# A change to a kernel

A Trainium2 kernel in Tile. Each change is traced through the code before it is run; then its result is given, and at the end why.

## The inputs

From the reference program:

~~~python
D_MODEL = 1024
BATCH = 1
SEQ = 1024
DEPTH = 1
MEM_LEN = 256
SSM_WIDTH = D_MODEL // 2
SSM_GROUP = 16
SSM_GROUPS = SSM_WIDTH // SSM_GROUP
SSM_STATE = 64
SSM_LOG_STEP_MIN = math.log(1e-3)
SSM_LOG_STEP_MAX = math.log(1e-1)
GLA_WIDTH = D_MODEL - SSM_WIDTH
GLA_HEADS = 4
GLA_DV = GLA_WIDTH // GLA_HEADS
GLA_DK = GLA_DV // 2
GLA_KEY_WIDTH = GLA_HEADS * GLA_DK
GLA_GATE_RANK = 16
GLA_TAU = 16.0
GLA_CHUNK = 16
MIX_WIDTH = SSM_WIDTH + GLA_WIDTH
IN_COLS = SSM_WIDTH + 2 * GLA_KEY_WIDTH + 2 * GLA_WIDTH + GLA_GATE_RANK
MEM_HEADS = 4
MEM_HEAD_DIM = D_MODEL // MEM_HEADS
D_FF = 4 * D_MODEL
DN_ALPHA = (2.0 * DEPTH) ** 0.25
DN_BETA = (8.0 * DEPTH) ** -0.25
LN_EPS = 1e-5
kernel_name = "hybrid_s5_gla_memxattn_deepnorm"
~~~

The reference program's inputs, by name, type and shape:

~~~text
x: float32 [1, 1024, 1024]
mem: float32 [1, 256, 1024]
emb_ln_g: float32 [1024]
emb_ln_b: float32 [1024]
mem_ln_g: float32 [1024]
mem_ln_b: float32 [1024]
w_in: float32 [1, 1024, 2064]
ssm_lam_re: float32 [1, 32, 64]
ssm_lam_im: float32 [1, 32, 64]
ssm_log_step: float32 [1, 32]
ssm_b_re: float32 [1, 32, 64, 16]
ssm_b_im: float32 [1, 32, 64, 16]
ssm_c_re: float32 [1, 32, 16, 64]
ssm_c_im: float32 [1, 32, 16, 64]
ssm_d: float32 [1, 32, 16]
w_glu: float32 [1, 512, 512]
b_glu: float32 [1, 512]
w_gate_up: float32 [1, 16, 256]
b_gate: float32 [1, 256]
gla_norm_g: float32 [1, 512]
w_out: float32 [1, 1024, 1024]
ln1_g: float32 [1, 1024]
ln1_b: float32 [1, 1024]
w_mq: float32 [1, 1024, 1024]
w_mkv: float32 [1, 1024, 2048]
w_mo: float32 [1, 1024, 1024]
ln2_g: float32 [1, 1024]
ln2_b: float32 [1, 1024]
w_ff1: float32 [1, 1024, 4096]
w_ff2: float32 [1, 4096, 1024]
ln3_g: float32 [1, 1024]
ln3_b: float32 [1, 1024]
~~~

## The kernel

This version passes the check below. Parts that the changes do not touch are left out, as marked.

~~~python
from contextlib import ExitStack
import concourse.bass as bass
import concourse.tile as tile
from concourse import mybir
from concourse._compat import with_exitstack
F32 = mybir.dt.float32
F32R = mybir.dt.float32r
I32 = mybir.dt.int32
U8 = mybir.dt.uint8
AF = mybir.ActivationFunctionType
ALU = mybir.AluOpType
AX = mybir.AxisListType
PSUM = bass.MemoryType.PSUM
DRAM = bass.MemoryType.DRAM
P = 128
D = 1024
SEQ = 1024
NT = SEQ // P
MEM = 256
NG = 32
NJ = NG // 2
SH = 16
T = 8
EPS = 1e-5
ALPHA = 2.0 ** 0.25
TAU = 16.0
LEVELS = (1, 2, 4, 8, 16, 32, 64)
MAGIC = 12582912.0
FP = 30
FA = 5
FB = 5
FT = 4
LIGHT = True
GA = 8
GB = 2.3
GC = 5
@with_exitstack
def hybrid_layer(
    ctx: ExitStack,
    tc: tile.TileContext,
    x, mem, emb_ln_g, emb_ln_b, mem_ln_g, mem_ln_b, w_in,
    ssm_lam_re, ssm_lam_im, ssm_log_step, ssm_b_re, ssm_b_im, ssm_c_re, ssm_c_im, ssm_d,
    w_glu, b_glu, w_gate_up, b_gate, gla_norm_g, w_out, ln1_g, ln1_b,
    w_mq, w_mkv, w_mo, ln2_g, ln2_b, w_ff1, w_ff2, ln3_g, ln3_b,
    out,
):
    nc = tc.nc
    V = nc.vector
    A = nc.scalar
    G = nc.gpsimd
    PE = nc.tensor
    x, mem, out = x[0], mem[0], out[0]
    w_in, w_glu, w_gate_up, w_out = w_in[0], w_glu[0], w_gate_up[0], w_out[0]
    w_mq, w_mkv, w_mo, w_ff1, w_ff2 = w_mq[0], w_mkv[0], w_mo[0], w_ff1[0], w_ff2[0]
    dram = ctx.enter_context(tc.tile_pool(name="dram", bufs=1, space=DRAM))
    h0_d = dram.tile([SEQ, D], F32, name="h0_d")
    u_d = dram.tile([512, T, P], F32, name="u_d")
    y_d = dram.tile([512, T, P], F32, name="y_d")
    gk_d = dram.tile([P, 2, SEQ], F32, name="gk_d")
    v_d = dram.tile([SEQ, 512], F32, name="v_d")
    sr_d = dram.tile([SEQ, 512], F32, name="sr_d")
    a_d = dram.tile([D, D], F32, name="a_d")
    vw_d = dram.tile([D, D], F32, name="vw_d")
    taps_d = dram.tile([NJ // 2, SH, 2, 2, 2 * P], F32, name="taps_d")
    const = ctx.enter_context(tc.tile_pool(name="const", bufs=1))
    small = ctx.enter_context(tc.tile_pool(name="small", bufs=4))
    rowp = ctx.enter_context(tc.tile_pool(name="rowp", bufs=1))
    rawp = ctx.enter_context(tc.tile_pool(name="rawp", bufs=4))
    wp = ctx.enter_context(tc.tile_pool(name="wp", bufs=5))
    arena = ctx.enter_context(tc.tile_pool(name="arena", bufs=9))
    stage = ctx.enter_context(tc.tile_pool(name="stage", bufs=2))
    psp = ctx.enter_context(tc.tile_pool(name="psp", bufs=2, space=PSUM))
    def slot(name, shape, dtype=F32):
        return arena.tile(shape, dtype, tag="s", name=name)
    def bank(tag="d", shape=(P, 512)):
        return psp.tile(list(shape), F32, tag=tag, bufs={"d": 3, "s": 3, "g": 2}[tag], name="ps_" + tag)
    def ts(e, o, i, s1, s2=None, op0=ALU.mult, op1=None):
        if s2 is None:
            e.tensor_scalar(out=o, in0=i, scalar1=s1, scalar2=None, op0=op0)
        else:
            e.tensor_scalar(out=o, in0=i, scalar1=s1, scalar2=s2, op0=op0, op1=op1)
    def tt(e, o, a, b, op):
        e.tensor_tensor(out=o, in0=a, in1=b, op=op)
    def stt(e, o, a, s, b, op0, op1):
        e.scalar_tensor_tensor(out=o, in0=a, scalar=s, in1=b, op0=op0, op1=op1)
    def act(o, i, f=AF.Copy, **kw):
        A.activation(out=o, in_=i, func=f, **kw)
    def split(hi, lo, src, scale=None, e=nc.vector):
        if scale is None:
            act(hi, src)
            tt(e, lo, src, hi.bitcast(F32), ALU.subtract)
        else:
            act(hi, src, scale=scale)
            stt(V, lo, src, scale, hi.bitcast(F32), ALU.mult, ALU.subtract)
    P3 = ((0, 0), (0, 1), (1, 0))
    def mm3(o, lhs, rhs, first, last):
        for n, (i, j) in enumerate(P3):
            PE.matmul(o, lhs(i), rhs(j), start=first and n == 0, stop=last and n == 2)
    def rsqrt(e, y, v, t):
        ts(e, y.bitcast(I32), v.bitcast(I32), -0.5, 1597463007.0, ALU.mult, ALU.add)
        for _ in range(3):
            stt(e, t, y, -0.5, y, ALU.mult, ALU.mult)
            tt(e, t, t, v, ALU.mult)
            stt(e, y, t, 1.5, y, ALU.add, ALU.mult)
    def rsqrt1(y, v, eps, t):
        vh, w = t[:, 0:1], t[:, 1:2]
        ts(V, vh, v, eps, -0.5, ALU.add, ALU.mult)
        ts(V, y.bitcast(I32), vh.bitcast(I32), -0.5, 1597463007.0 - 2.0 ** 30 - 2.0 ** 22, ALU.mult, ALU.add)
        for _ in range(3):
            stt(V, w, y, vh, y, ALU.mult, ALU.mult)
            stt(V, y, w, 1.5, y, ALU.add, ALU.mult)
    ident = const.tile([P, P], F32, name="ident")
    G.memset(ident, 0.0)
    G.affine_select(out=ident, in_=ident, compare_op=ALU.not_equal, fill=1.0, base=0,
                    pattern=[[-1, P]], channel_multiplier=1)
    def weight(src, shape, e=nc.vector):
        raw = rawp.tile(shape, F32, tag="raw", name="raw")
        nc.sync.dma_start(out=raw, in_=src)
        hl = wp.tile([P, 2] + list(shape[1:]), F32R, tag="w", name="hl")
        split(hl[:, 0], hl[:, 1], raw, e=e)
        return hl
    def wcols(src, k0, c0, e=nc.vector):
        return weight(src[k0 * P:(k0 + 2) * P, c0:c0 + 512].rearrange("(k p) n -> p k n", p=P), [P, 2, 512], e)
    def ln_rows(g, b):
        r = rowp.tile([P, 2, D], F32, tag="row", name="row")
        for i, v in enumerate((g, b)):
            if len(v.shape) == 1:
                v = v.rearrange("(o n) -> o n", o=1)
            nc.sync.dma_start(out=r[:, i, :], in_=v.to_broadcast([P, D]))
        return r
    def layer_norm(xt, rows, light=False):
        st = small.tile([P, 2, 6], F32, tag="st", name="st")
        mv = small.tile([P, 2], F32, tag="mv", name="mv")
        tq = small.tile([P, 4], F32, tag="tq", name="tq")
        for i in range(2):
            V.bn_stats(out=st[:, i, :], in_=xt[:, i * 512:(i + 1) * 512])
        V.bn_aggr(out=mv, in_=st)
        rsqrt1(tq[:, 0:1], mv[:, 1:2], EPS, tq[:, 1:3])
        lo_, hi_ = slice(0, 512), slice(512, D)
        if light:
            stt(V, xt[:, lo_], xt[:, lo_], mv[:, 0:1], rows[:, 0, lo_], ALU.subtract, ALU.mult)
            stt(V, tq[:, 3:4], mv[:, 0:1], -1.0, tq[:, 0:1], ALU.mult, ALU.mult)
            act(xt[:, hi_], xt[:, hi_], AF.Identity, scale=tq[:, 0:1], bias=tq[:, 3:4])
            tt(G, xt[:, hi_], xt[:, hi_], rows[:, 0, hi_], ALU.mult)
        else:
            stt(V, xt, xt, mv[:, 0:1], rows[:, 0, :], ALU.subtract, ALU.mult)
            act(xt[:, hi_], xt[:, hi_], scale=tq[:, 0:1])
        stt(V, xt[:, lo_], xt[:, lo_], tq[:, 0:1], rows[:, 1, lo_], ALU.mult, ALU.add)
        tt(G, xt[:, hi_], xt[:, hi_], rows[:, 1, hi_], ALU.add)
    def transposes(src_ap, dst):
        for b in range(2):
            pt = bank("s", (P, 4, P))
            for j in range(4):
                PE.transpose(pt[:, j, :], src_ap(4 * b + j), ident)
            hi, lo = dst(b)
            split(hi, lo, pt)
    mrow = slot("mrow", [P, 4, D])
    mnT = slot("mnT", [P, 2, 8, MEM], F32R)
    prm_s = slot("prm", [P, 4096])
    onerow = const.tile([1, P], F32, name="onerow")
    G.memset(onerow, 1.0)
    vecs = [prm_s[0:1, 0:D]]
    def spread(dst, src):
        for n in range(2):
            ps = bank("d")
            PE.matmul(ps, onerow, src[:, n * 512:(n + 1) * 512], start=True, stop=True)
            act(dst[:, n * 512:(n + 1) * 512], ps)
    for mt in range(2):
        nc.sync.dma_start(out=mrow[:, 2 + mt, :], in_=mem[mt * P:(mt + 1) * P, :])
        if mt == 0:
            nc.sync.dma_start(out=vecs[0], in_=mem_ln_b.rearrange("(o n) -> o n", o=1))
            nc.sync.dma_start(out=mrow[:, 0, :], in_=mem_ln_g.rearrange("(o n) -> o n", o=1).to_broadcast([P, D]))
    spread(mrow[:, 1, :], vecs[0])
    for mt in range(2):
        xm = mrow[:, 2 + mt, :]
        layer_norm(xm, mrow)
        transposes(lambda k: xm[:, k * P:(k + 1) * P],
                   lambda b: tuple(mnT[:, hl, 4 * b:4 * b + 4, mt * P:(mt + 1) * P] for hl in range(2)))
    def h0(k, hl):
        return h0T[k // 4][hl][:, k % 4, :]
    class Filler:
        def __init__(self, *streams):
            self.streams = list(streams)
        def __iter__(self):
            for z in self.streams:
                yield from z
        def run(self, us=1e9):
            while us > 0 and self.streams:
                c = next(self.streams[0], None)
                if c is None:
                    self.streams.pop(0)
                else:
                    us -= c
    def alternate(*streams):
        streams = [(iter(z), n) for z, n in streams]
        while streams:
            for z in list(streams):
                for _ in range(z[1]):
                    c = next(z[0], None)
                    if c is None:
                        streams.remove(z)
                        break
                    yield c
    def mem_w(c0):
        return [weight(w_mkv[kk * 512:(kk + 1) * 512, c0:c0 + 256].rearrange("(k p) n -> p k n", p=P), [P, 4, 256], G)
                for kk in range(2)]
    def mem_proj(ws):
        ps = bank("d", (P, 2, MEM))
        for dk in range(2):
            for k in range(8):
                mm3(ps[:, dk, :], lambda i: ws[k // 4][:, i, k % 4, dk * P:(dk + 1) * P],
                    lambda j: mnT[:, j, k, :], k == 0, k == 7)
            yield 2.6
        o = stage.tile([P, 2, 2, MEM], F32R, tag="kv", bufs=1, name="kvT")
        split(o[:, 0], o[:, 1], ps)
        return o
    def mem_load(h):
        ws = mem_w(h * 256)
        raws = []
        for ch in range(2):
            raw = rawp.tile([P, 4, 256], F32, tag="raw", name="wq")
            nc.sync.dma_start(out=raw, in_=w_mq[ch * 512:(ch + 1) * 512, h * 256:(h + 1) * 256]
                              .rearrange("(k p) n -> p k n", p=P))
            raws.append(raw)
        return ws, raws
    def mem_wqT(raw, tag):
        wq = wp.tile([P, 2, 2, 512], F32R, tag="w", name="wqT")
        for dk in range(2):
            ps = bank(tag, (P, 4, P))
            for ck in range(4):
                PE.transpose(ps[:, ck, :], raw[:, ck, dk * P:(dk + 1) * P], ident)
            split(wq[:, 0, dk, :], wq[:, 1, dk, :], ps.rearrange("p a c -> p (a c)"))
        return wq
    def mem_stream(heads, tag):
        nxt = mem_load(heads[0])
        yield 0
        for h in heads:
# ... lines 238 to 244 left out
            for r0 in range(0, D, 256):
                ps = bank("d", (P, 2, MEM))
                for c in range(2):
                    ck = r0 // P + c
                    for dk in range(2):
                        mm3(ps[:, c, :], lambda i: wq[ck // 4][:, i, dk, ck % 4 * P:(ck % 4 + 1) * P],
                            lambda j: kT[:, j, dk, :], dk == 0, dk == 1)
                st = stage.tile([P, 2, MEM], F32, tag="rt", bufs=3, name="ast")
                act(st, ps)
                nc.scalar.dma_start(out=a_d[r0:r0 + 256, h * 256:(h + 1) * 256].rearrange("(c p) m -> p c m", p=P),
                                  in_=st)
                yield 1.3
            wo = [weight(w_mo[h * 256:(h + 1) * 256, n * 512:(n + 1) * 512].rearrange("(k p) n -> p k n", p=P),
                         [P, 2, 512], G) for n in range(2)]
            vT = yield from mem_proj(ws)
# ... lines 260 to 262 left out
            for n in range(2):
                for mt in range(2):
                    ps = bank()
                    for dk in range(2):
                        mm3(ps, lambda i: vT[:, i, dk, mt * P:(mt + 1) * P], lambda j: wo[n][:, j, dk, :],
                            dk == 0, dk == 1)
                    st = stage.tile([P, 512], F32, tag="rt", bufs=3, name="vst")
                    act(st, ps)
                    r0 = h * 256 + mt * P
                    nc.scalar.dma_start(out=vw_d[r0:r0 + P, n * 512:(n + 1) * 512], in_=st)
                    yield 1.3
    def z_block(w, tok, t, epi):
        po = bank()
        for k in range(8):
            mm3(po, lambda i: tok(h0(k, i), t), lambda j: w[k // 2][:, j, k % 2, :], k == 0, k == 7)
        epi(t, po)
    def z_tm(w, tok, epi):
        for t in range(NT):
            z_block(w, tok, t, epi)
    def tok_block(ap, t):
        return ap[:, t * P:(t + 1) * P]
    def tok_stride(ap, t):
        return ap.rearrange("p (c t) -> p t c", t=T)[:, t, :]
    def load_x(th):
        for i in range(4):
            tk = th * 4 + i
            nc.sync.dma_start(out=xs[th][:, i, :], in_=x[tk * P:(tk + 1) * P, :])
    fill = Filler(mem_stream([0], "g"))
    fill.run(6)
    xs = [slot("xs0", [P, 4, D])]
    load_x(0)
    fill.run(0.5)
    rows = ln_rows(emb_ln_g, emb_ln_b)
    fill.run(3.5)
    h0T = [[slot(f"h0T{kh}{hl}", [P, 4, SEQ], F32R) for hl in range(2)] for kh in range(2)]
    fill.run()
    xs.append(slot("xs1", [P, 4, D]))
    load_x(1)
    wr = [wcols(w_in, 2 * kp, 1536, G if kp % 2 else V) for kp in range(4)]
    ng = prm_s[:, 2944:3456]
    nc.sync.dma_start(out=ng, in_=gla_norm_g.to_broadcast([P, 512]))
    ts(G, ng, ng, 0.5)
    srs = []
    def r_epi(t, po):
        th_ = stage.tile([P, 512], F32, tag="rt", bufs=3, name="rt")
        act(th_, po, AF.Tanh, scale=0.5)
        if srs:
            srs.pop()()
        stt(V, th_, th_, 1.0, po, ALU.add, ALU.mult)
        tt(G if t < NT - 2 else V, th_, th_, ng, ALU.mult)
        srs.append(lambda: nc.scalar.dma_start(out=sr_d[t * P:(t + 1) * P, :], in_=th_))
    def embed(tk):
        xt = xs[tk // 4][:, tk % 4, :]
        layer_norm(xt, rows, LIGHT)
        transposes(lambda k: xt[:, k * P:(k + 1) * P],
                   lambda b: tuple(h0T[b][hl][:, :, tk * P:(tk + 1) * P] for hl in range(2)))
        nc.scalar.dma_start(out=h0_d[tk * P:(tk + 1) * P, :], in_=xt)
    for tk in range(3):
        embed(tk)
        if tk:
            z_block(wr, tok_block, tk - 1, r_epi)
    mask = const.tile([P, 5, 64], U8, name="mask")
    mk = prm_s[:, 1792:1792 + 5 * P].rearrange("p (a t) -> p a t", a=5)
    ii, jj, xf, gt, ge = (mk[:, i, :] for i in range(5))
    ii, jj = ii.bitcast(I32), jj.bitcast(I32)
    G.iota(ii, pattern=[[1, P]], base=0, channel_multiplier=0)
    G.iota(jj, pattern=[[0, P]], base=0, channel_multiplier=1)
    tt(V, gt, ii, jj, ALU.is_gt)
    tt(V, ii, ii, jj, ALU.bitwise_xor)
    tt(V, xf, ii, gt, ALU.mult)
    def right(ap, s, two):
        return ap.rearrange("p (n w s) -> p n w s", w=2, s=s)[:, :, two, :]
    for li, s in enumerate(LEVELS[:5]):
        ts(V, ge, xf, float(s), op0=ALU.is_ge)
        stt(V, mask[:, li, :].rearrange("p (n s) -> p n s", s=s), right(xf, s, 1), float(2 * s),
            right(ge, s, 1), ALU.is_lt, ALU.mult)
    scr = prm_s[:, 0:1024].rearrange("p (a j) -> p a j", j=NJ)
    scr_n = [0]
    def pt(n=1):
        i = scr_n[0]
        scr_n[0] += n
        return scr[:, i, :] if n == 1 else scr[:, i:i + n, :]
    e = V
    pm = stage.tile([P, P], F32, tag="cn", name="pm")
    lst = const.tile([P, 2], F32, name="lst")
    G.memset(pm, 0.0)
    nc.sync.dma_start(out=pm[0:16, :], in_=ssm_lam_re[0].rearrange("(j g) p -> j (g p)", g=2))
    nc.sync.dma_start(out=pm[32:48, :], in_=ssm_lam_im[0].rearrange("(j g) p -> j (g p)", g=2))
    nc.sync.dma_start(out=lst[64:80, :], in_=ssm_log_step[0].rearrange("(j g) -> j g", g=2))
    G.tensor_copy(out=pm[64:80, :].rearrange("j (g p) -> j g p", g=2),
                  in_=lst[64:80, :].unsqueeze(2).to_broadcast([16, 2, 64]))
    pps = bank("g")
    PE.transpose(pps[:, 0:P], pm, ident)
    prm = pt(6)
    V.tensor_copy(prm.rearrange("p a j -> p (a j)"), pps[:, 0:96])
    lr, li, ls = prm[:, 0, :], prm[:, 2, :], prm[:, 4, :]
    cps = bank("g", (P, 4, P))
    for ri, c in enumerate((ssm_c_re, ssm_c_im)):
        for jh in range(2):
            cn = stage.tile([P, P], F32, tag="cn", name="cn")
            for g in range(2):
                nc.sync.dma_start(out=cn[:, g * 64:(g + 1) * 64],
                                  in_=c[0].rearrange("(j g) h p -> g j h p", g=2)[g, jh * 8:(jh + 1) * 8])
            PE.transpose(cps[:, ri * 2 + jh, :], cn, ident)
    cst = prm_s[:, 2432:2944]
    V.tensor_copy(cst, cps.rearrange("p a b -> p (a b)"))
    for tk in range(3, NT):
        embed(tk)
        z_block(wr, tok_block, tk - 1, r_epi)
    wup = [prm_s[0:32, z:z + P] for z in (2304, 3968)]
    for a in range(2):
        for r in range(2):
            nc.sync.dma_start(out=wup[a][16 * r:16 * r + 16, :], in_=w_gate_up[:, a * P:(a + 1) * P])
    bgate = const.tile([P, 2], F32, name="bgate")
    nc.sync.dma_start(out=bgate, in_=b_gate.rearrange("o (t p) -> p (o t)", p=P))
    wg_raw = stage.tile([P, 8, 16], F32, tag="cn", name="wg_raw")
    nc.sync.dma_start(out=wg_raw, in_=w_in[:, 2048:2064].rearrange("(k p) n -> p k n", p=P))
    wg = wp.tile([P, 8, 32], F32R, tag="w", name="wg")
    split(wg[:, :, 0:16], wg[:, :, 16:32], wg_raw)
    glr = [prm_s[0:32, z:z + 512] for z in (1792, 3456)]
    for th in range(2):
        po = bank()
        for k in range(8):
            for j in range(2):
                PE.matmul(po[0:32, :], wg[:, k, :], h0(k, j)[:, th * 512:(th + 1) * 512],
                          start=k == 0 and j == 0, stop=k == 7 and j == 1)
        act(glr[th], po[0:32])
    z_block(wr, tok_block, NT - 1, r_epi)
    srs.pop()()
    def gate(th, a):
        po = bank("s")
        PE.matmul(po, wup[a], glr[th], start=True, stop=True)
        t1, t2 = (stage.tile([P, 512], F32, tag="rt", bufs=3, name="gst") for _ in range(2))
        act(t1, po, AF.Abs, bias=bgate[:, a:a + 1])
        act(t1, t1, AF.Exp, scale=-1.0)
        act(t1, t1, AF.Ln, bias=1.0)
        ts(V, t2, po, bgate[:, a:a + 1], 0.0, ALU.add, ALU.min)
        tt(V, t2, t2, t1, ALU.subtract)
        nc.sync.dma_start(out=gk_d[:, a, th * 512:(th + 1) * 512], in_=t2)
    gates = [(th, a) for th in range(2) for a in range(2)]
    par = rowp.tile([P, 2176], F32, tag="row", name="par")
    par_n = [0]
    def keep(*dims):
        n = 1
        for d in dims:
            n *= d
        o = par_n[0]
        par_n[0] += n
        names = "abcd"[:len(dims)]
        return par[:, o:o + n].rearrange("p (" + " ".join(names) + ") -> p " + " ".join(names),
                                         **dict(zip(names, dims)))
    C2 = keep(2, NJ, SH)
    V.tensor_copy(C2.rearrange("p r j h -> p (r j h)"), cst)
    Dt, e2 = keep(NJ), keep(SH)
    for gl in range(2):
        pr_ = slice(64 * gl, 64 * gl + SH)
        nc.sync.dma_start(out=Dt[pr_], in_=ssm_d[0].rearrange("(j g) h -> g h j", g=2)[gl])
        G.tensor_copy(out=e2[pr_], in_=ident[pr_, pr_])
    LOG2E, LN2H, LN2L = 1.4426950408889634, 0.693359375, -2.12194440e-4
    etmp = [pt() for _ in range(6)]
    def exp_parts(z):
        zc, n, r, em, sc, kk = etmp
        ex, ex1 = pt(), pt()
        ts(e, zc, z, 88.0, -90.0, ALU.min, ALU.max)
        ts(e, n, zc, LOG2E, MAGIC, ALU.mult, ALU.add)
        ts(e, n, n, MAGIC, op0=ALU.subtract)
        stt(e, r, n, -LN2H, zc, ALU.mult, ALU.add)
        stt(e, r, n, -LN2L, r, ALU.mult, ALU.add)
        ts(e, em, r, 1.0 / 5040)
        for c in (1.0 / 720, 1.0 / 120, 1.0 / 24, 1.0 / 6, 0.5, 1.0):
            stt(e, em, em, c, r, ALU.add, ALU.mult)
        ts(e, kk, n, 127.0, 0.0, ALU.add, ALU.max)
        ts(e, sc.bitcast(I32), kk, 8388608.0)
        stt(e, ex, em, 1.0, sc, ALU.add, ALU.mult)
        tt(e, em, em, sc, ALU.mult)
        stt(e, ex1, sc, -1.0, em, ALU.add, ALU.add)
        return ex, ex1
    def cmul(e, o_re, o_im, a_re, a_im, b_re, b_im, t):
        tt(e, o_re, a_re, b_re, ALU.mult)
        tt(e, t, a_im, b_im, ALU.mult)
        tt(e, o_re, o_re, t, ALU.subtract)
        tt(e, o_im, a_re, b_im, ALU.mult)
        tt(e, t, a_im, b_re, ALU.mult)
        tt(e, o_im, o_im, t, ALU.add)
    step, _ = exp_parts(ls)
    zre, zim = pt(), pt()
    tt(e, zre, lr, step, ALU.mult)
    tt(e, zim, li, step, ALU.mult)
    mag, mag1 = exp_parts(zre)
    kk, hh, x2, sn, cm1, cs = (pt() for _ in range(6))
    ts(e, kk, zim, 0.15915494309189535, MAGIC, ALU.mult, ALU.add)
    ts(e, kk, kk, MAGIC, op0=ALU.subtract)
    src = zim
    for c in (6.28125, 0.0019350051879882812, 3.0199159819e-07):
        stt(e, hh, kk, -c, src, ALU.mult, ALU.add)
        src = hh
    ts(e, hh, hh, 0.5)
    tt(e, x2, hh, hh, ALU.mult)
    f = [1.0]
    for i in range(1, 18):
        f.append(f[-1] * i)
    ts(e, sn, x2, -1.0 / f[15])
    for i, sg in ((13, 1), (11, -1), (9, 1), (7, -1), (5, 1), (3, -1)):
        stt(e, sn, sn, sg / f[i], x2, ALU.add, ALU.mult)
    stt(e, sn, sn, 1.0, hh, ALU.add, ALU.mult)
    ts(e, cs, x2, 1.0 / f[16])
    for i, sg in ((14, -1), (12, 1), (10, -1), (8, 1), (6, -1), (4, 1), (2, -1)):
        stt(e, cs, cs, sg / f[i], x2, ALU.add, ALU.mult)
    ts(e, cs, cs, 1.0, op0=ALU.add)
    stt(e, cm1, sn, -2.0, sn, ALU.mult, ALU.mult)
    stt(e, sn, sn, 2.0, cs, ALU.mult, ALU.mult)
    ts(e, cs, cm1, 1.0, op0=ALU.add)
    pw = keep(2, 9, NJ)
    tw = pt(4)
# ... lines 477 to 481 left out
    while n < 8:
        bc = [pw[:, r, n, :].unsqueeze(1).to_broadcast([P, n, NJ]) for r in range(2)]
        cmul(e, pw[:, 0, n + 1:2 * n + 1, :], pw[:, 1, n + 1:2 * n + 1, :],
             pw[:, 0, 1:n + 1, :], pw[:, 1, 1:n + 1, :], bc[0], bc[1], tw[:, 0:n, :])
# ... lines 486 to 498 left out
    for Et, cnt in ((E0, 16), (E1, 8)):
# ... lines 500 to 502 left out
        while n < cnt:
            bc = [z.unsqueeze(1).to_broadcast([P, n, NJ]) for z in (pr, pi_)]
            cmul(e, Et[:, 0, n:2 * n, :], Et[:, 1, n:2 * n, :], Et[:, 0, 0:n, :], Et[:, 1, 0:n, :],
                 bc[0], bc[1], te[:, 0:n, :])
            o = (pt(), pt())
            cmul(e, o[0], o[1], pr, pi_, pr, pi_, tw[:, 0, :])
            pr, pi_ = o
            n *= 2
    nre, den, fre, fim = (pt() for _ in range(4))
    tt(e, nre, mag1, cs, ALU.mult)
    tt(e, nre, nre, cm1, ALU.add)
    tt(e, den, lr, lr, ALU.mult)
    tt(e, fre, li, li, ALU.mult)
    tt(e, den, den, fre, ALU.add)
    V.reciprocal(den, den)
    aim = pw[:, 1, 1, :]
    tt(e, fre, nre, lr, ALU.mult)
    tt(e, hh, aim, li, ALU.mult)
    tt(e, fre, fre, hh, ALU.add)
    tt(e, fre, fre, den, ALU.mult)
    tt(e, fim, aim, lr, ALU.mult)
    tt(e, hh, nre, li, ALU.mult)
    tt(e, fim, fim, hh, ALU.subtract)
    tt(e, fim, fim, den, ALU.mult)
    Bb = keep(2, NJ, SH)
    b2 = prm_s[:, 1024:1792].rearrange("p (r j h) -> p r j h", r=3, j=NJ)
    for ri, b in enumerate((ssm_b_re, ssm_b_im)):
        nc.sync.dma_start(out=b2[:, ri], in_=b[0].rearrange("(j g) p h -> (g p) j h", g=2))
    cmul(G, Bb[:, 0], Bb[:, 1], b2[:, 0], b2[:, 1], fre.unsqueeze(2).to_broadcast([P, NJ, SH]),
         fim.unsqueeze(2).to_broadcast([P, NJ, SH]), b2[:, 2])
    NB = 2
    class Batch:
        def __init__(self, bt):
            self.bt = bt
            sa = slot("s5", [P, 4096])
            def region(o, pat, **kw):
                n = 1
                for v in kw.values():
                    n *= v
                return sa[:, o:o + n].rearrange(pat, **kw)
            self.uT = region(0, "p (g c) -> p g c", g=2 * NB, c=P)
            self.Mt = region(512, "p (g j n) -> p g j n", j=NB, g=2, n=P)
            self.Wt = region(1024, "p (r j n) -> p r j n", r=2, j=NB, n=P)
            self.wtmp = region(1536, "p (r j n) -> p r j n", r=2, j=NB, n=P)
            self.Sz = region(1024, "p (g j c) -> p g j c", j=NB, g=2, c=P)
            self.rot = region(2048, "p (r j c) -> p r j c", r=2, j=NB, c=P)
            self.rs = region(2560, "p (r j c) -> p r j c", r=2, j=NB, c=P)
            self.Vt = region(3072, "p (g j t h) -> p g j t h", g=2, j=NB, t=9, h=SH)
            self.tmp = region(3648, "p (j c) -> p j c", j=NB, c=P)
            self.tmp9 = [region(z, "p (j t h) -> p j t h", j=NB, t=9, h=SH) for z in (2560, 3648)]
            self.Bz = region(3936, "p (g j h) -> p g j h", g=2, j=NB, h=SH)
    rows2 = [slice(0, 64), slice(64, 128)]
    def s5_t0(b):
        j0 = b.bt * NB
        js = slice(j0, j0 + NB)
        shp = [P, NB, T, SH]
        p_ = [pw[:, r, 0:8, js].rearrange("p t j -> p j t")[:, :, ::-1].unsqueeze(3).to_broadcast(shp) for r in range(2)]
        q_ = [Bb[:, r, js, :].unsqueeze(2).to_broadcast(shp) for r in range(2)]
        w_ = [b.wtmp[:, r].rearrange("p j (t h) -> p j t h", t=T) for r in range(2)]
        t_ = [b.rs[:, r].rearrange("p j (t h) -> p j t h", t=T) for r in range(2)]
        for e, r in ((V, 0), (G, 1)):
# ... lines 564 to 566 left out
        shp9 = [P, NB, 9, SH]
        p_ = [pw[:, r, :, js].rearrange("p t j -> p j t").unsqueeze(3).to_broadcast(shp9) for r in range(2)]
        q_ = [C2[:, r, js, :].unsqueeze(2).to_broadcast(shp9) for r in range(2)]
        for r in range(2):
            tt(V, b.tmp9[0], q_[0], p_[r], ALU.mult)
            tt(G, b.tmp9[1], q_[1], p_[1 - r], ALU.mult)
            for gl in range(2):
                o, t0, t1 = (z.rearrange("p j t h -> p (j t h)")
                             for z in (b.Vt[rows2[r], gl], b.tmp9[0][rows2[gl]], b.tmp9[1][rows2[gl]]))
                if r:
                    stt(V, o, t0, -1.0, t1, ALU.mult, ALU.subtract)
                else:
                    tt(V, o, t0, t1, ALU.subtract)
                G.tensor_copy(out=b.Bz[rows2[r], gl], in_=Bb[rows2[gl], r, js, :])
        shc = [P, NB, 8, 16]
        ea = [E1[:, r, :, js].rearrange("p a j -> p j a").unsqueeze(3).to_broadcast(shc) for r in range(2)]
        eb = [E0[:, r, :, js].rearrange("p a j -> p j a").unsqueeze(2).to_broadcast(shc) for r in range(2)]
        rv = [b.rot[:, r].rearrange("p j (a b) -> p j a b", a=8) for r in range(2)]
        cmul(G, rv[0], rv[1], ea[0], ea[1], eb[0], eb[1], b.tmp.rearrange("p j (a b) -> p j a b", a=8))
    def s5_t1(b):
        wps = bank("g", (P, 2 * NB, P))
        for r in range(2):
            for j in range(NB):
                PE.transpose(wps[:, r * NB + j, :], b.wtmp[:, r, j, :], ident)
        act(b.Wt.rearrange("p r j n -> p (r j n)"), wps.rearrange("p a n -> p (a n)"))
    def s5_t2(b):
        j0 = b.bt * NB
        tps = bank("g", (P, NB, P))
        taps = b.rs.rearrange("p r j c -> p (r j c)").rearrange("p (j n) -> p j n", j=NB)
        G.memset(taps[0:80, :, 0:P], 0.0)
        for gl in range(2):
            pr_ = slice(64 * gl, 64 * gl + SH)
            for j in range(NB):
                PE.matmul(tps[pr_, j, :], b.Bz[:, gl, j, :], b.Vt[:, gl, j, 0:8, :].rearrange("p t h -> p (t h)"),
                          start=True, stop=True)
            act(taps[pr_, :, P:2 * P], tps[pr_])
            for j in range(NB):
# ... lines 604 to 606 left out
        for gl in range(2):
            nc.sync.dma_start(out=td[:, gl], in_=taps[64 * gl:64 * gl + SH])
        for t in range(T):
            nc.sync.dma_start(out=b.Mt[t * SH:(t + 1) * SH].rearrange("h g j n -> h (g j) n"),
                              in_=td.rearrange("h g j n -> h (g j) n")[:, :, P - t * SH:2 * P - t * SH])
    def s5_m1(b):
        for g in range(2 * NB):
            r0 = (2 * b.bt * NB + g) * SH
            nc.sync.dma_start(out=b.uT[:, g, :], in_=u_d[r0:r0 + SH].rearrange("h t c -> t h c"))
    def s5_m2(b):
        js = slice(b.bt * NB, b.bt * NB + NB)
        rs, rot, tmp, Sz = b.rs, b.rot, b.tmp, b.Sz
        bps = bank("s", (P, 2, NB, P))
        for j in range(NB):
            for gl in range(2):
                for r in range(2):
                    PE.matmul(bps[gl * 64:gl * 64 + 64, r, j, :], b.Wt[:, r, j, gl * 64:gl * 64 + 64],
                              b.uT[:, 2 * j + gl, :], start=True, stop=True)
        tt(V, rs[:, 0], bps[:, 0], rot[:, 0], ALU.mult)
        tt(V, tmp, bps[:, 1], rot[:, 1], ALU.mult)
# ... lines 627 to 629 left out
        tt(V, rs[:, 1], rs[:, 1], tmp, ALU.subtract)
        act(tmp, m8[:, js].unsqueeze(2).to_broadcast([P, NB, P]))
        G.memset(tmp[:, :, 0:1], 0.0)
        for r in range(2):
# ... lines 634 to 644 left out
    def s5_m3(b):
        yps = bank("s", (P, 2 * NB, P))
        for j in range(NB):
            for gl in range(2):
                g = 2 * j + gl
                PE.matmul(yps[:, g, :], b.Mt[:, gl, j, :], b.uT[:, g, :], start=True, stop=False)
                PE.matmul(yps[:, g, :], b.Vt[:, gl, j, 1:9, :].rearrange("p t h -> p (t h)"), b.Sz[:, gl, j, :],
                          start=False, stop=True)
        gl1 = b.rs.rearrange("p r j c -> p (r j) c")
        act(gl1, yps, AF.Square)
        ts(V, gl1, gl1, 0.044715, 1.0, ALU.mult, ALU.add)
        tt(V, gl1, gl1, yps, ALU.mult)
        act(gl1, gl1, AF.Tanh, scale=0.7978845608028654)
        stt(V, gl1, gl1, 1.0, yps, ALU.add, ALU.mult)
        for g in range(2 * NB):
            r0 = (2 * b.bt * NB + g) * SH
            nc.sync.dma_start(out=y_d[r0:r0 + SH].rearrange("h t c -> t h c"), in_=gl1[:, g, :])
    NBT = NJ // NB
    bat = {}
    def s5(stage_, i):
        if i < NBT:
            if stage_ is s5_t0:
                bat[i] = Batch(i)
            stage_(bat[i])
# ... lines 669 to 672 left out
    def z_fm(w, fo, th):
        po = bank()
        for k in range(8):
            mm3(po, lambda i: w[k // 2][:, i, k % 2, fo * P:(fo + 1) * P],
                lambda j: h0(k, j)[:, th * 512:(th + 1) * 512], k == 0, k == 7)
        return po
    def z_stream():
        wu = [wcols(w_in, 2 * kp, 0) for kp in range(4)]
        yield 0
        wqk = []
        for fo in range(4):
            us = stage.tile([P, T, P], F32, tag="kv", bufs=1, name="us")
# ... lines 685 to 695 left out
        for fo in range(4):
            for th in range(2):
                po = z_fm(wqk, fo, th)
                act(qk[:, fo, th * 512:(th + 1) * 512], po, scale=0.125 if fo < 2 else 1.0)
                if fo == 3:
                    wv += [wcols(w_in, 2 * kp, 1024) for kp in (2 * th, 2 * th + 1)]
                yield 5.1
        for t in range(NT):
            po = bank()
            for k in range(8):
                mm3(po, lambda i: tok_block(h0(k, i), t), lambda j: wv[k // 2][:, j, k % 2, :], k == 0, k == 7)
            vs = stage.tile([P, 512], F32, tag="rt", bufs=3, name="vs")
# ... lines 708 to 736 left out
    dc, o = {}, 0
    for s in LEVELS + (P,):
        w = 2 * SEQ // s
        dc[s] = g1[:, o:o + w].rearrange("p (a t) -> p a t", a=2)
        o += w
    dc_all = g1[:, 0:o]
    nc.sync.dma_start(out=dc[1], in_=gk_d)
    for s in LEVELS:
        pair = dc[s].rearrange("p a (n w) -> p a n w", w=2)
        tt(V, dc[2 * s], pair[:, :, :, 0], pair[:, :, :, 1], ALU.add)
    act(dc_all, dc_all, AF.Exp, scale=1.0 / TAU)
    Y = [slot(f"Y{i}", [P, 4, SEQ]) for i in range(2)]
# ... lines 749 to 751 left out
    bglu = const.tile([P, 4], F32, name="bglu")
    nc.sync.dma_start(out=bglu, in_=b_glu.rearrange("o (k p) -> p (o k)", p=P))
    ts(G, bglu, bglu, 0.5)
    def glu_stream():
        wgl = [wcols(w_glu, 2 * kp, 0) for kp in range(2)]
        for k in range(4):
            nc.sync.dma_start(out=Y[0][:, k, :], in_=y_d[k * P:(k + 1) * P].rearrange("f t c -> f (t c)"))
            split(glu_s[0][:, k, :], glu_s[1][:, k, :], Y[0][:, k, :])
        yield 0
        for fo in range(4):
            for th in range(2):
                cs_ = slice(th * 512, (th + 1) * 512)
                po = bank()
                for k in range(4):
                    mm3(po, lambda i: wgl[k // 2][:, i, k % 2, fo * P:(fo + 1) * P], lambda j: glu_s[j][:, k, cs_],
                        k == 0, k == 3)
                sg = sg_[th]
                act(sg, po, AF.Tanh, scale=0.25, bias=bglu[:, fo:fo + 1])
                stt(V, Y[0][:, fo, cs_], sg, 1.0, Y[0][:, fo, cs_], ALU.add, ALU.mult)
                yield 2.6
    fill = Filler(alternate((glu_stream(), 1), (fill, 1)))
    fill.run(GA)
    rw = rowp.tile([P, 2048], F32, tag="row", name="rw")
    Q = g2.rearrange("p (a h t) -> p a h t", a=2, h=2)
    K = qk[:, 2:4, :]
    Am = g3.rearrange("p (c h t) -> p c h t", c=8, h=4)
    S = rw[:, 0:256].rearrange("p (a v) -> p a v", a=2)
# ... lines 779 to 783 left out
    hrow = [slice(0, 64), slice(64, 128)]
    def pick(ap, s, two):
        return ap.rearrange("p a (n w s) -> p a n w s", w=2, s=s)[:, :, :, two, :]
    def scores(c, s, po):
        for a in range(2):
            xr = Q[:, a, :, c * P:(c + 1) * P].rearrange("p h (n w s) -> p h n w s", w=2, s=s)[:, :, :, 1, :]
            PE.matmul(po[:, 2 * a:2 * a + 2], K[:, a, c * P:(c + 1) * P], xr, start=True, stop=True)
    prod = y1f[:, 0:2048].rearrange("p (a t) -> p a t", a=2)
    ones2 = const.tile([P, 2], F32, name="ones2")
# ... lines 793 to 795 left out
    def diagonal(hb):
# ... lines 797 to 799 left out
        tt(G, prod[:, :, tb], qk[:, 0:2, tb], K[:, :, tb], ALU.mult)
        po = bank("g", (P, 4, 2, 2))
        for c in range(4):
            for a in range(2):
                PE.matmul(po[:, c, a, :], prod[:, a, (4 * hb + c) * P:(4 * hb + c + 1) * P], ones2, start=True, stop=True)
        dg = small.tile([P, 16], F32, tag="dg", bufs=2, name="dg")
        V.tensor_copy(dg, po.rearrange("p c a h -> p (c a h)"))
        tt((G, V)[hb], Am[:, 4 * hb:4 * hb + 4].rearrange("p c h t -> p (c h) t"),
           ident.unsqueeze(1).to_broadcast([P, 16, P]), dg.unsqueeze(2).to_broadcast([P, 16, P]), ALU.mult)
    def level(hb, li, s):
        for cp in range(2 * hb, 2 * hb + 2):
            ps = bank("g", (P, 2, 4, 64))
# ... lines 812 to 833 left out
    for li, s in enumerate(LEVELS):
# ... lines 835 to 837 left out
    class Act:
        def __init__(self, name):
            self.t, self.name = {}, name
        def __call__(self, kh, th):
            if (kh, th) not in self.t:
                self.t[kh, th] = slot(f"{self.name}{kh}{th}", [P, 2, 4, 512], F32R)
            return self.t[kh, th]
        def lhs(self, k, i, t):
            return self(k // 4, t // 4)[:, i, k % 4, (t % 4) * P:(t % 4 + 1) * P]
        def rhs(self, k, j, th):
            return self(k // 4, th)[:, j, k % 4, :]
        def dst(self, t):
            return lambda b: tuple(self(b, t // 4)[:, hl, :, (t % 4) * P:(t % 4 + 1) * P] for hl in range(2))
    v_ = [qk[:, 0, z:z + 512] for z in (0, 512)]
    sr_ = [qk[:, 1, z:z + 512] for z in (0, 512)]
    def gla_load(tk):
        nc.sync.dma_start(out=v_[tk % 2], in_=v_d[tk * P:(tk + 1) * P, :])
        nc.sync.dma_start(out=sr_[tk % 2], in_=sr_d[tk * P:(tk + 1) * P, :])
    def gla_keys(tk):
        kp_ = bank("s", (P, 2, P))
        for a in range(2):
            PE.transpose(kp_[:, a, :], K[:, a, tk * P:(tk + 1) * P], ident)
        act(ktm_[tk % 2].rearrange("p (a d) -> p a d", a=2), kp_)
    def gla_chunk(tk):
# ... lines 862 to 878 left out
        sq = small.tile([P, 12], F32, tag="sq", name="sq")
# ... lines 880 to 886 left out
    def gla_out(tk):
        yp = bank("s", (P, 4, P))
        for h in range(4):
            PE.transpose(yp[:, h, :], on_[tk % 2][:, h * P:(h + 1) * P], ident)
        act(Y[1][:, :, tk * P:(tk + 1) * P], yp)
    ya = Act("y")
    def y_split(kh, th):
        for k in range(4):
            hi, lo = (ya(kh, th)[:, i, k, :] for i in range(2))
            if kh:
                split(hi, lo, Y[1][:, k, th * 512:(th + 1) * 512])
            else:
                hi, lo = (z.rearrange("p (c t) -> p c t", t=T) for z in (hi, lo))
                src = Y[0][:, k, :].rearrange("p (t c) -> p c t", t=T)[:, th * 64:(th + 1) * 64, :]
                split(hi, lo, src, scale=0.25)
    gla_load(0)
    gla_keys(0)
    for tk in range(NT + 1):
# ... lines 905 to 917 left out
    def flush(keep=0):
        while len(late) > keep:
            late.pop(0)()
    def dense(a, wsrc, epi, lag, w=None):
        for n in range(2):
            if n or w is None:
                w = [wcols(wsrc, 2 * kp, n * 512, V if n else G) for kp in range(4)]
            for t in range(NT):
                po = bank()
                for k in range(8):
                    mm3(po, lambda i: a.lhs(k, i, t), lambda j: w[k // 2][:, j, k % 2, :], k == 0, k == 7)
                flush(lag - 1)
                epi(n, t, po)
    R = [slot(f"R{th}", [P, 4, D]) for th in range(2)]
    def res(t):
        return R[t // 4][:, t % 4, :]
    for t in range(NT):
        nc.sync.dma_start(out=res(t), in_=h0_d[t * P:(t + 1) * P, :])
    def post_norm(nxt, rows):
        def epi(n, t, po):
            r = res(t)[:, n * 512:(n + 1) * 512]
            stt(V, r, r, ALPHA, po, ALU.mult, ALU.add)
            if n == 0:
                late.append(lambda: None)
            else:
                layer_norm(res(t), rows)
                late.append(lambda: transposes(lambda k: res(t)[:, k * P:(k + 1) * P], nxt.dst(t)))
        return epi
# ... lines 946 to 948 left out
    def softmax_epi(n, t, po):
        sm = small.tile([P, 3, 2], F32, tag="sm", name="sm")
        V.reduce_max(out=sm[:, 0, :], in_=po.rearrange("p (h m) -> p h m", h=2), axis=AX.X)
        ts(V, sm[:, 0, :], sm[:, 0, :], -1.0 / 16.0)
        pr_ = stage.tile([P, 2, MEM], F32, tag="rt", bufs=3, name="prob")
# ... lines 954 to 958 left out
        def tail():
            pt_ = bank("s", (P, 4, P))
            for b in range(4):
                PE.transpose(pt_[:, b, :], pr_[:, b // 2, (b % 2) * P:(b % 2 + 1) * P], ident)
            hi, lo = pa.dst(t)(n)
            split(hi, lo, pt_)
# ... lines 965 to 969 left out
    NGRP = 16
    def up_begin(g):
        gT = slot("gT", [P, 2, 2, SEQ], F32R)
        w1 = [weight(w_ff1[:, fc * P:(fc + 1) * P].rearrange("(k p) n -> p k n", p=P), [P, 8, P], V if g > 1 else G)
              for fc in (2 * g, 2 * g + 1)]
        return gT, w1
    def up_half(gT, w1, th):
        for f_ in range(2):
            po = bank()
            for k in range(8):
                mm3(po, lambda i: w1[f_][:, i, k, :], lambda j: h2.rhs(k, j, th), k == 0, k == 7)
            rl = stage.tile([P, 512], F32, tag="rt", bufs=3, name="rl")
            act(rl, po, AF.Relu)
            tt(G, rl, rl, rl, ALU.mult)
            split(gT[:, f_, 0, th * 512:(th + 1) * 512], gT[:, f_, 1, th * 512:(th + 1) * 512], rl)
    def down(gs, gTs):
        ws = [weight(w_ff2[fc * P:(fc + 1) * P, :], [P, D]) for g in gs for fc in (2 * g, 2 * g + 1)]
        for t in range(NT):
            st = small.tile([P, 2, 6], F32, tag="st", name="st")
# ... lines 989 to 1002 left out
    def last_norm(t, st):
        mv = small.tile([P, 2], F32, tag="mv", name="mv")
        tq = small.tile([P, 4], F32, tag="tq2", name="tq2")
        V.bn_aggr(out=mv, in_=st)
# ... lines 1007 to 1042 left out
_INS = ['x', 'mem', 'emb_ln_g', 'emb_ln_b', 'mem_ln_g', 'mem_ln_b', 'w_in', 'ssm_lam_re', 'ssm_lam_im',
# ... lines 1044 to 1046 left out
_OUTS = [((1, 1024, 1024), 'float32')]
def kernel(**inputs):
# ... lines 1049 to 1055 left out
    for name in _INS:
# ... lines 1057 to 1060 left out
        args.append(nc.dram_tensor(f"in_{name}_dram", a.shape, _mybir.dt.from_np(a.dtype), kind="ExternalInput").ap())
    for i, (shape, dtype) in enumerate(_OUTS):
        dt = _mybir.dt.from_np(_np.dtype(dtype))
        args.append(nc.dram_tensor(f"out_{i}_dram", shape, dt, kind="ExternalOutput").ap())
# ... lines 1065 to 1070 left out
~~~

## The check

Each version is built for the chip and then run in the instruction-level simulator with its race detector on. The run must end, and the outputs must be finite and agree with the reference within bounds. A version can fail by a data race, a semaphore race, a deadlock, NaN or inf, wrong values, a read of memory that it has not written, or a refusal by the build. The simulator fills memory that was never written with NaN and refuses most reads of bytes that still belong to an earlier tile. Tile gives a tile its slot at its first write; tiles of one tag take their slots in the order in which the code first writes them, while other ready work may be reordered; a deadlock over slots is found when the kernel is built.

## Change 1, to the kernel above

~~~diff
--- before.py
+++ after.py
@@ -30,7 +30,10 @@
 FA = 5
 FB = 5
 FT = 4
-LIGHT = True
+LIGHT = 255
+ACTS = 170
+MODE = 0
+MW = 3
 GA = 8
 GB = 2.3
 GC = 5
@@ -128,13 +131,21 @@
                 v = v.rearrange("(o n) -> o n", o=1)
             nc.sync.dma_start(out=r[:, i, :], in_=v.to_broadcast([P, D]))
         return r
-    def layer_norm(xt, rows, light=False):
-        st = small.tile([P, 2, 6], F32, tag="st", name="st")
+    def layer_norm(xt, rows, light=False, junk=None):
         mv = small.tile([P, 2], F32, tag="mv", name="mv")
         tq = small.tile([P, 4], F32, tag="tq", name="tq")
-        for i in range(2):
-            V.bn_stats(out=st[:, i, :], in_=xt[:, i * 512:(i + 1) * 512])
-        V.bn_aggr(out=mv, in_=st)
+        if junk is None:
+            st = small.tile([P, 2, 6], F32, tag="st", name="st")
+            for i in range(2):
+                V.bn_stats(out=st[:, i, :], in_=xt[:, i * 512:(i + 1) * 512])
+            V.bn_aggr(out=mv, in_=st)
+        else:
+            sm = small.tile([P, 2], F32, tag="sm2", name="sm2")
+            act(junk, xt, AF.Identity, accum_out=sm[:, 0:1])
+            ts(V, sm[:, 0:1], sm[:, 0:1], -1.0 / D)
+            act(junk, xt, AF.Square, bias=sm[:, 0:1], accum_out=sm[:, 1:2])
+            ts(V, mv, sm, -1.0)
+            ts(V, mv[:, 1:2], sm[:, 1:2], 1.0 / D)
         rsqrt1(tq[:, 0:1], mv[:, 1:2], EPS, tq[:, 1:3])
         lo_, hi_ = slice(0, 512), slice(512, D)
         if light:
@@ -157,23 +168,15 @@
     mrow = slot("mrow", [P, 4, D])
     mnT = slot("mnT", [P, 2, 8, MEM], F32R)
     prm_s = slot("prm", [P, 4096])
-    onerow = const.tile([1, P], F32, name="onerow")
-    G.memset(onerow, 1.0)
-    vecs = [prm_s[0:1, 0:D]]
-    def spread(dst, src):
-        for n in range(2):
-            ps = bank("d")
-            PE.matmul(ps, onerow, src[:, n * 512:(n + 1) * 512], start=True, stop=True)
-            act(dst[:, n * 512:(n + 1) * 512], ps)
+    junk = prm_s[:, 1024:2048]
     for mt in range(2):
         nc.sync.dma_start(out=mrow[:, 2 + mt, :], in_=mem[mt * P:(mt + 1) * P, :])
         if mt == 0:
-            nc.sync.dma_start(out=vecs[0], in_=mem_ln_b.rearrange("(o n) -> o n", o=1))
-            nc.sync.dma_start(out=mrow[:, 0, :], in_=mem_ln_g.rearrange("(o n) -> o n", o=1).to_broadcast([P, D]))
-    spread(mrow[:, 1, :], vecs[0])
+            for i, v in enumerate((mem_ln_g, mem_ln_b)):
+                nc.sync.dma_start(out=mrow[:, i, :], in_=v.rearrange("(o n) -> o n", o=1).to_broadcast([P, D]))
     for mt in range(2):
         xm = mrow[:, 2 + mt, :]
-        layer_norm(xm, mrow)
+        layer_norm(xm, mrow, junk=junk if mt else None)
         transposes(lambda k: xm[:, k * P:(k + 1) * P],
                    lambda b: tuple(mnT[:, hl, 4 * b:4 * b + 4, mt * P:(mt + 1) * P] for hl in range(2)))
     def h0(k, hl):
@@ -202,7 +205,7 @@
                         break
                     yield c
     def mem_w(c0):
-        return [weight(w_mkv[kk * 512:(kk + 1) * 512, c0:c0 + 256].rearrange("(k p) n -> p k n", p=P), [P, 4, 256], G)
+        return [weight(w_mkv[kk * 512:(kk + 1) * 512, c0:c0 + 256].rearrange("(k p) n -> p k n", p=P), [P, 4, 256], V if MW >> kk & 1 else G)
                 for kk in range(2)]
     def mem_proj(ws):
         ps = bank("d", (P, 2, MEM))
@@ -313,7 +316,7 @@
         srs.append(lambda: nc.scalar.dma_start(out=sr_d[t * P:(t + 1) * P, :], in_=th_))
     def embed(tk):
         xt = xs[tk // 4][:, tk % 4, :]
-        layer_norm(xt, rows, LIGHT)
+        layer_norm(xt, rows, LIGHT >> tk & 1, junk if ACTS >> tk & 1 else None)
         transposes(lambda k: xt[:, k * P:(k + 1) * P],
                    lambda b: tuple(h0T[b][hl][:, :, tk * P:(tk + 1) * P] for hl in range(2)))
         nc.scalar.dma_start(out=h0_d[tk * P:(tk + 1) * P, :], in_=xt)
@@ -321,21 +324,6 @@
         embed(tk)
         if tk:
             z_block(wr, tok_block, tk - 1, r_epi)
-    mask = const.tile([P, 5, 64], U8, name="mask")
-    mk = prm_s[:, 1792:1792 + 5 * P].rearrange("p (a t) -> p a t", a=5)
-    ii, jj, xf, gt, ge = (mk[:, i, :] for i in range(5))
-    ii, jj = ii.bitcast(I32), jj.bitcast(I32)
-    G.iota(ii, pattern=[[1, P]], base=0, channel_multiplier=0)
-    G.iota(jj, pattern=[[0, P]], base=0, channel_multiplier=1)
-    tt(V, gt, ii, jj, ALU.is_gt)
-    tt(V, ii, ii, jj, ALU.bitwise_xor)
-    tt(V, xf, ii, gt, ALU.mult)
-    def right(ap, s, two):
-        return ap.rearrange("p (n w s) -> p n w s", w=2, s=s)[:, :, two, :]
-    for li, s in enumerate(LEVELS[:5]):
-        ts(V, ge, xf, float(s), op0=ALU.is_ge)
-        stt(V, mask[:, li, :].rearrange("p (n s) -> p n s", s=s), right(xf, s, 1), float(2 * s),
-            right(ge, s, 1), ALU.is_lt, ALU.mult)
     scr = prm_s[:, 0:1024].rearrange("p (a j) -> p a j", j=NJ)
     scr_n = [0]
     def pt(n=1):
@@ -530,6 +518,21 @@
         nc.sync.dma_start(out=b2[:, ri], in_=b[0].rearrange("(j g) p h -> (g p) j h", g=2))
     cmul(G, Bb[:, 0], Bb[:, 1], b2[:, 0], b2[:, 1], fre.unsqueeze(2).to_broadcast([P, NJ, SH]),
          fim.unsqueeze(2).to_broadcast([P, NJ, SH]), b2[:, 2])
+    mask = const.tile([P, 5, 64], U8, name="mask")
+    mk = prm_s[:, 0:5 * P].rearrange("p (a t) -> p a t", a=5)
+    ii, jj, xf, gt, ge = (mk[:, i, :] for i in range(5))
+    ii, jj = ii.bitcast(I32), jj.bitcast(I32)
+    G.iota(ii, pattern=[[1, P]], base=0, channel_multiplier=0)
+    G.iota(jj, pattern=[[0, P]], base=0, channel_multiplier=1)
+    tt(V, gt, ii, jj, ALU.is_gt)
+    tt(V, ii, ii, jj, ALU.bitwise_xor)
+    tt(V, xf, ii, gt, ALU.mult)
+    def right(ap, s, two):
+        return ap.rearrange("p (n w s) -> p n w s", w=2, s=s)[:, :, two, :]
+    for li, s in enumerate(LEVELS[:5]):
+        ts(V, ge, xf, float(s), op0=ALU.is_ge)
+        stt(V, mask[:, li, :].rearrange("p (n s) -> p n s", s=s), right(xf, s, 1), float(2 * s),
+            right(ge, s, 1), ALU.is_lt, ALU.mult)
     NB = 2
     class Batch:
         def __init__(self, bt):
~~~

### Trace

1. The hunks, in order.
- Constants: `LIGHT = 255`, `ACTS = 170` (bits 1, 3, 5, 7), `MODE = 0`, `MW = 3`.
- `layer_norm` gains a `junk` path: tag `sm2` in `small`, two ScalarE activations with `accum_out`, three `ts` on VectorE; `mv` is written from `sm`.
- `onerow`, `vecs`, `spread` are removed (two "d" banks, a write of `prm_s[0:1, 0:D]`); `mem_ln_b` arrives by broadcast DMA into `mrow[:, 1, :]`; `junk = prm_s[:, 1024:2048]`; memory tile `mt = 1` uses it.
- `mem_w`: the `lo` subtraction moves from G to V for `kk = 0, 1`.
- `embed`: `light` is 1 for all eight tiles; `junk` for `tk = 1, 3, 5, 7`.
- The mask block leaves its place after `embed(2)`.
- It returns after the `Bb` `cmul`, with `mk` moved from `prm_s[:, 1792:2432]` to `prm_s[:, 0:640]`.

2. The new statistics path, for `mt = 1`. `act(junk, xt, AF.Identity, accum_out=sm[:, 0:1])` has `xt` and `junk` both [128, 1024] fp32 in SBUF; column 0 gets the row sum. `ts(V, sm[:, 0:1], sm[:, 0:1], -1.0 / D)` makes it minus the mean. The Trainium skill, ScalarE: Activation LUTs, gives the form `func(scale * in + bias)` with a per-partition pointer bias allowed, so the `Square` yields the centred squares, and column 1 their sum. `ts(V, mv, sm, -1.0)` writes the mean and a negative sum; `ts(V, mv[:, 1:2], sm[:, 1:2], 1.0 / D)` overwrites column 1 with the variance. Is `sm` read whole before it is written? Both columns are written by then. Whether the accumulator starts at zero for each activation, the Trainium skill does not say; this stays a small open risk. `rsqrt1` reads `mv[:, 1:2]` after the overwrite.

3. Does `junk` (columns 1024 to 2047) overlap live data? `ng` is 2944 to 3455, `cst` 2432 to 2943, `scr` 0 to 1023: all outside. `glr[0]` is 1792 to 2303 on partitions 0 to 31, `b2` is 1024 to 1791: both inside, but both are first written after the loop `for tk in range(3, NT)`, whose last trip `embed(7)` holds the last write of `junk`. Those are write-after-write pairs in one tile, which Tile orders by program order. Nothing reads `junk`, so this closes.

4. The removal of `spread`. `mrow[:, 1, :]` is now written by the DMA with `i = 1` at `mt == 0`, before `layer_norm` reads `rows[:, 1, lo_]`. `prm_s` is now first written by the `mt = 1` activation instead of a DMA; arena holders at that time are `mrow`, `mnT`, `prm`, three of nine, so the later first write starves nothing. The "d" tag loses two tiles and no wait on them remains. Partition 0 of `scr` is no longer pre-written, but each `pt()` value printed is written on all 128 partitions before use.

5. `mem_w`: `tt(V, lo, raw, hi.bitcast(F32), subtract)` has two SBUF inputs, both starting at partition 0, the same quadrant, which is legal for VectorE. `MW >> kk & 1` parses as `(MW >> kk) & 1` and is 1 for both. `LIGHT >> tk & 1` is 1 for `tk = 0..7`, the old behaviour. `MODE` appears in no changed line.

6. The moved mask block. `mk = prm_s[:, 0:5 * P]` puts `ii` at columns 0 to 127, `jj` 128 to 255, `xf` 256 to 383, `gt` 384 to 511, `ge` 512 to 639. `scr` is `prm_s[:, 0:1024]` cut into 64 entries of 16 columns, so the block overwrites entries 0 to 39. The entries as `pt` hands them out:
- `prm = pt(6)`: 0 to 5 (`lr` 0, `li` 2, `ls` 4);
- `etmp`: 6 to 11;
- first `exp_parts`: 12, 13 (`step`);
- `zre, zim`: 14, 15;
- second `exp_parts`: 16 (`mag`), 17 (`mag1`);
- `kk, hh, x2, sn, cm1, cs`: 18 to 23;
- `tw`: 24 to 27;
- entries from 28 on: lines 477 to 502, partly left out, then the loop pairs `o`, then `nre, den, fre, fim`.

7. Is any of entries 0 to 39 read after the block? Printed readers of `lr`, `li`, `mag1`, `cs`, `cm1`, `hh`, `fre`, `fim`, `tw` all stand before it; the last is `cmul(G, Bb[:, 0], ...)`, directly above, and the `iota` writes follow these readers, as write-after-read pairs that Tile tracks on the tile where they share columns. After the block, `s5_t0` reads `pw`, `Bb`, `C2` (all from `keep`, in `par`) and `E0`, `E1`; `s5_m2` reads `m8[:, js]`; `Dt`, `e2` come from `keep`. The definitions of `E0`, `E1`, `m8`, `te` lie in lines 486 to 502, left out.

8. What the printed counts fix about those four. `par` has 2176 columns. Printed `keep` calls: `C2` 512, `Dt` 16, `e2` 16, `pw` 2·9·16 = 288, `Bb` 512, together 1344; 832 remain. `E0` is indexed `[:, r, 0:16, js]`, so 2·16·16 = 512; `E1` 2·8·16 = 256. That leaves 64, enough for `m8` at 16 (1344 + 768 + 16 = 2128). In `scr`, 28 entries are used, the loop takes two per trip over up to 4 + 3 trips (14), and the final four make 46, leaving at most about 18. `E0` needs 32 entries and cannot be in `scr`; `te[:, 0:8, :]` needs 8, after which `E1` at 16 entries would not fit either. `m8` at one entry fits in either place, and no printed line decides it. If it came from `pt()` near entry 28, it would lie in columns 448 on, inside `gt`, and hold zeros and ones: finite wrong values. The spare room in `par` is consistent with `keep`, which is the helper used for every printed S5 value that outlives the setup.

9. The block's own reads. `ii`, `jj` come from two `G.iota` writes, each on all partitions, and are read by VectorE; `gt` is written before `xf` reads it, `ge` before the `stt`. The stale floats in those columns are overwritten first. `mask` is read only in the GLA part (`level`, left out), which stands well below the new position. The name `right` moves with the block; the loop variables `li` and `s` are rebound there. Before the change the mask loop bound `li` ahead of `lr, li, ls = ...`; now it rebinds `li` to the integer 4 afterwards. The last printed use of `li` as a tensor is `tt(e, hh, nre, li, ALU.mult)`, above the block, and the later `for li, s in enumerate(LEVELS)` rebinds it again. `gt`, `ge`, `xf`, `ii`, `jj` collide with no printed setup name.

10. Space and slots. `small` gains tag `sm2`, four small buffers per partition; `const` loses `onerow`. Growth is on the order of a hundred bytes. Each `sm` is released after the last `ts` of its own call, so four slots cannot cycle. `const` tiles carry their own names, so the later first write of `mask` waits on nothing.

11. Weighing. No printed line shows a fault that is certain. The riskiest new access is the write of `mk` over `scr` entries 0 to 39; for printed values it is closed by its position after `cmul(G, Bb[:, 0], Bb[:, 1], ...)`, the last printed reader of `scr`, and by the counts of step 8 for `E0` and `E1`. The open point is where `m8` lives, which would give wrong values; second is the builder's handling of `accum_out`. The forecast is that the version passes.

Verdict before the run: it passes the check (chance of passing: 70 in 100).

### Result

The version passed the check.

## Why change 1 passed

A near version produced NaN or inf:

~~~text
NonfiniteError: par_1082 has 85 nonfinite elements, 4.150390625%
~~~

From that version to this one:

~~~diff
--- before.py
+++ after.py
@@ -169,5 +169,5 @@
     mnT = slot("mnT", [P, 2, 8, MEM], F32R)
     prm_s = slot("prm", [P, 4096])
-    junk = prm_s[:, 0:D]
+    junk = prm_s[:, 1024:2048]
     for mt in range(2):
         nc.sync.dma_start(out=mrow[:, 2 + mt, :], in_=mem[mt * P:(mt + 1) * P, :])
~~~

The easiest place to break was the dump area of the new statistics path. `act(junk, xt, AF.Identity, accum_out=sm[:, 0:1])` and the `Square` after it overwrite 1024 columns of `prm_s` on all 128 partitions, in memory tile `mt = 1` and in `embed` tiles 1, 3, 5 and 7. The rule comes from the code: those columns must hold nothing live across any such write.

`junk = prm_s[:, 1024:2048]` keeps it: `scr` ends at column 1023, `cst` starts at 2432, and `glr[0]` and `b2` are first written after `embed(7)`. The mask block also left 1792 onward.

The near version has `junk = prm_s[:, 0:D]`, exactly `scr`. `V.tensor_copy(prm.rearrange("p a j -> p (a j)"), pps[:, 0:96])` fills columns 0 to 95 before `for tk in range(3, NT)`; `embed` 3, 5 and 7 then replace `lr`, `li`, `ls` with squared centred inputs. `step` is then the exponential of such a square, `zre = lr * step` is non-negative and can be large, and `exp_parts(zre)` clamps only at 88, so `mag` can reach about 1.6e38, whose square overflows fp32. The lines that first fill `pw` are left out.

The message names `par_1082` with 85 elements at 4.150390625%, that is 85 of 2048, or 128 by 16: one `NJ`-wide value, likely a row of `pw` or `m8`. Program order causes this overwrite, so a chip would likely suffer it too (not run).

The trace in hindsight. Step 3 decided it: it tested `junk` against `scr`, `ng`, `cst`, `glr[0]` and `b2`. It missed `wup[0]` at 2304, also outside the range.

Step 4, "each `pt()` value printed is written on all 128 partitions before use", holds for the printed uses, since `cmul` writes its scratch `t` before reading it; uses of `tw` in the left-out lines cannot be checked, and `te` is not a printed `pt()` value. Step 10 is wrong on the net space: "Growth is on the order of a hundred bytes" counts the four small `sm2` buffers but not the removal of `onerow`, 128 fp32 values or 512 bytes of column space, so the change frees SBUF. 

Steps 7 and 8 rested on left-out lines for `E0`, `E1`, `m8`, `te`; the counts 1344, 832, 64, 2128 and 46 recompute. The pass settles, in the simulator only, that `accum_out` builds and gives correct sums per activation; the accumulator's starting value on the chip is not run.

To carry over. When a change adds a discard output or scratch region inside a tile that is shared by column ranges, list every range of that tile with its first write and last read in program order, and check that none that overlaps the new region is live across any write of it, later loop trips included.
